# A change to a kernel

A Trainium2 kernel in raw Bass. Each change is traced through the code before it is run; then its result is given, and at the end why.

## The inputs

From the reference program:

~~~python
D_MODEL = 1024
BATCH = 1
SEQ = 512
DEPTH = 2
DEC_BATCH = 8
DEC_SEQ = 4
PAST_LEN = 4096
PAGE_SIZE = 128
GDN_HEADS = 4
GDN_DK = 128
GDN_DV = 128
GLA_HEADS = 4
GLA_DK = 64
GLA_DV = 128
GLA_GATE_RANK = 16
GLA_GATE_NORMALIZER = 16.0
SSD_HEADS = 8
SSD_HEADDIM = 64
SSD_GROUPS = 2
SSD_DSTATE = 128
CONV_WIDTH = 4
CHUNK = 64
D_FF = 2816
N_BRANCHES = 3
NORM_EPS = 1e-6
GDN_QK = GDN_HEADS * GDN_DK
GDN_V = GDN_HEADS * GDN_DV
GDN_CONV_DIM = 2 * GDN_QK + GDN_V
GLA_QK = GLA_HEADS * GLA_DK
GLA_V = GLA_HEADS * GLA_DV
SSD_INNER = SSD_HEADS * SSD_HEADDIM
SSD_BC = SSD_GROUPS * SSD_DSTATE
SSD_CONV_DIM = SSD_INNER + 2 * SSD_BC
IN_SIZES = (GDN_CONV_DIM, GDN_V, GDN_HEADS, GDN_HEADS,
            GLA_QK, GLA_QK, GLA_V, GLA_V, GLA_GATE_RANK,
            SSD_INNER, SSD_CONV_DIM, SSD_HEADS,
            N_BRANCHES * D_MODEL)
D_IN = sum(IN_SIZES)
kernel_name = 'hybrid_gdn_gla_ssd_macaron_step'
~~~

The reference program's inputs, by name, type and shape:

~~~text
x_prompt: float32 [1, 512, 1024]
x_sample: float32 [8, 4, 1024]
state_gdn_conv: float32 [2, 8, 3, 1536]
state_gdn: float32 [2, 8, 4, 128, 128]
state_gla: float32 [2, 8, 4, 64, 128]
state_ssd_conv: float32 [2, 8, 3, 1024]
state_ssd: float32 [2, 8, 8, 64, 128]
ffn1_norm_pre: float32 [2, 1024]
ffn1_norm_post: float32 [2, 1024]
ffn1_w_gate: float32 [2, 1024, 2816]
ffn1_w_up: float32 [2, 1024, 2816]
ffn1_w_down: float32 [2, 2816, 1024]
mix_norm_pre: float32 [2, 1024]
mix_norm_post: float32 [2, 1024]
w_in: float32 [2, 1024, 8224]
b_merge: float32 [2, 3, 1024]
gdn_conv_w: float32 [2, 1536, 4]
gdn_A_log: float32 [2, 4]
gdn_dt_bias: float32 [2, 4]
gdn_norm: float32 [2, 128]
gla_gate_up: float32 [2, 16, 256]
gla_gate_bias: float32 [2, 256]
gla_norm: float32 [2, 128]
ssd_conv_w: float32 [2, 1024, 4]
ssd_conv_b: float32 [2, 1024]
ssd_A_log: float32 [2, 8]
ssd_dt_bias: float32 [2, 8]
ssd_D: float32 [2, 8]
ssd_norm: float32 [2, 512]
w_br_gdn: float32 [2, 512, 1024]
w_br_gla: float32 [2, 512, 1024]
w_br_ssd: float32 [2, 512, 1024]
w_out: float32 [2, 1024, 1024]
ffn2_norm_pre: float32 [2, 1024]
ffn2_norm_post: float32 [2, 1024]
ffn2_w_gate: float32 [2, 1024, 2816]
ffn2_w_up: float32 [2, 1024, 2816]
ffn2_w_down: float32 [2, 2816, 1024]
~~~

## The kernel

This version passes the check below. Parts that the changes do not touch are left out, as marked.

~~~python
from contextlib import ExitStack
from itertools import chain, product as product_of
import concourse.bass as bass
import numpy as np
from concourse import mybir
P = 128
D_MODEL, DEPTH, D_FF = 1024, 2, 2816
SEQ, DEC_BATCH, DEC_SEQ = 512, 8, 4
SAMPLE = DEC_BATCH * DEC_SEQ
T = SEQ + SAMPLE
HALF = T // 2
KD = D_MODEL // P
KF = D_FF // P
EPS = 1e-6
C = 128
CHUNKS = SEQ // C
STEPS = CHUNKS + 1
HEADS = 4
SSD_HEADS = 8
GDN_SCALE, GLA_SCALE = 128 ** -0.5, 64 ** -0.5
# ... lines 21 to 23 left out
GQ, GK, GV, GZ = 0, 4, 8, 12
LQ, LK, LV, LG = 16, 18, 20, 24
SZ, SX, SB, SC = 28, 32, 36, 38
SMALL = 40
TILES = 41
CONV_TILES = 20
ROW_A, ROW_B, ROW_DT, ROW_R = 0, 32, 64, 96
# ... lines 31 to 35 left out
IDENT, TRI, REV, MASK = 0, 128, 256, 384
ONES = MASK + LEVELS * 128
TRI_S, REV_S, ROWS, EPSC, EPSROW = ONES + 128, ONES + 160, ONES + 192, ONES + 208, ONES + 209
CAUSAL, CAUSAL_S = ONES + 212, ONES + 340
NCONST = ONES + 372
B = 64
# ... lines 42 to 44 left out
FFN_BLOCKS = UPS + DOWNS
B_FFN1, B_PROJ = 0, FFN_BLOCKS
# ... lines 47 to 49 left out
BLOCKS = B_FFN2 + FFN_BLOCKS
# ... lines 51 to 56 stand in the diff
LN_EXP = "natural_log_exp_and_others"
# ... lines 58 to 63 left out
        self.layer, self.n, self.states, self.levels = layer, n, states, levels
        self.cols = cols
        self.prompt = states == 1
        self.once = layer * STEPS + c
# ... lines 68 to 76 left out
def steps_of(layer):
    return [prompt_step(layer, c) for c in range(CHUNKS)] + [sample_step(layer)]
# ... lines 79 to 95 stand in the diff
FIRST = 0
# ... lines 97 to 101 left out
def branch_of(prompt, sample, steps):
    return chain(*(prompt(step) for step in steps[:CHUNKS]), sample(steps[CHUNKS]))
def together(order, **stages):
    for name in order:
        next(stages[name])
    for rest in stages.values():
        assert next(rest, "through") == "through"
def trunk(nc, io):
    ctx = ExitStack()
    with ctx:
        base = -(-nc.sbuf_base // 64) * 64
        def at(name, offset, shape, dt=F32):
            return nc.alloc_sbuf_tensor_at(name, shape, dt, offset=base + offset)
        def sem(name):
            return ctx.enter_context(nc.semaphore(name))
        TB = T * 4
# ... lines 118 to 124 left out
        RING = place[0]
# ... lines 126 to 128 left out
        cst = put("cst", [P, NCONST])
# ... lines 130 to 138 left out
        R = place[0]
        assert base + R + 68 * TB <= nc.sbuf_usable_end, (base + R + 68 * TB, nc.sbuf_usable_end)
        def row(name, r, shape, dt=F32, more=0):
            return at(name, R + r * TB + more, shape, dt)
        hh, hl = row("hh", 0, [P, KD, T], F32R), row("hl", 8, [P, KD, T], F32R)
        ah, al = row("ah", 16, [P, KF, T], F32R), row("al", 38, [P, KF, T], F32R)
        f = row("f", 60, [P, KD, T])
        hf = row("hf", 60, [P, KD, T])
        sq = row("sq", 0, [P, KD, T])
# ... lines 148 to 153 left out
        proj = row("proj", 16, [P, TILES, T])
# ... lines 155 to 160 left out
        cs_s = row("cs_s", 66, [P, CONV_TILES, DEC_BATCH, 3], more=256)
# ... lines 162 to 179 stand in the diff
        (xb, aab), (xtb, xo), (ppb, aax) = (half_slots(s, 9 + i) for i, s in enumerate(
            (("xb", "aab"), ("xtb", "xo"), ("ppb", "aax"))))
        g_skq = work("g_skq", 13, 2)
# ... lines 183 to 189 stand in the diff
            vt=at("t_vt", RING + 26624, [P, 512]),
# ... lines 191 to 194 left out
            att=at("t_att", RING + 30976, [P, HEADS * SAMPLE]),
            rc=at("t_rc", R + 58 * TB, [P, SAMPLE]), vc=at("t_vc", R + 58 * TB + 128, [P, 4 * SAMPLE]),
            z=at("t_z", R + 58 * TB + 1024, [P, 256]))
        F0, W0 = R + 60 * TB, RING + 24576
        gla_prompt = dict(
            dl=at("l_dl", F0, [P, LEVELS, 256]),
# ... lines 201 to 207 stand in the diff
            **{n: at(f"s_{n}", RING + 16384 + 2048 * i, [P, 512]) for i, n in enumerate("xd xe s bt".split())})
# ... lines 209 to 216 left out
        V, Z = (GV, LV, SX), (GZ, LG, SZ)
# ... lines 218 to 221 left out
        norm_places = [[at(f"n_{s}{i}", RING + p, [P, 512]) for s, p in zip(("sq", "rs", "nt"), places)]
# ... lines 223 to 229 stand in the diff
        ones = cst[:, ONES:ONES + P]
        epsc = cst[:, EPSC:EPSC + 1]
# ... lines 232 to 234 left out
        def batches(ap, k):
            return ap.rearrange("p (k b t) -> p k b t", k=k, t=DEC_SEQ)
        def wide_batches(ap, k):
            return ap.rearrange("p (k j s) -> p k j s", k=k, s=32)[:, :, :, 0:DEC_SEQ]
        def narrow_batches(ap, i):
            return ap[:, :, i * 16:(i + 1) * 16].rearrange("p k (j t) -> p k j t", t=DEC_SEQ)
        def tokens(b):
            return slice(DEC_SEQ * b, DEC_SEQ * (b + 1))
        def group(b, rows=DEC_SEQ):
            return slice(32 * (b % 4), 32 * (b % 4) + rows)
        def pair(slot):
            return ps[:, 2 * slot:2 * slot + 2, 0:HALF]
        def halves(ap):
            return ap.rearrange("p (a t) -> p a t", a=2)
# ... lines 249 to 259 left out
        ah_done, al_done = sem("ah_done"), sem("al_done")
        out_done = sem("out_done")
        evict_done, small_done = sem("evict_done"), sem("small_done")
# ... lines 263 to 271 stand in the diff
        s_ = {s: sem("s_" + s) for s in (
            "bc d dx sa st tr ea ce att xd xe bt y yo yc su sm s mp skc wide").split()}
        zeroed = sem("zeroed")
        st_in = [sem(f"st_in{b}") for b in range(3)]
        st_prompt, st_out = sem("st_prompt"), sem("st_out")
# ... lines 277 to 286 left out
        def value(eng, v):
            if not isinstance(v, int):
                eng.compute_val(v)
                eng.wait_ge(started, 1)
            return v
        def further(eng, v):
            if not isinstance(v, int):
                eng.compute_val(v)
                eng.wait_ge(loaded, 48)
            return v
# ... lines 297 to 354 left out
                       lambda j: tiles("narrow", layer)[:, 2 * j:2 * j + 2, :])
# ... lines 356 to 408 left out
        def _(pe):
# ... lines 410 to 425 left out
            def product(layer, first, i, j, per, slot, nk, moving, start=True, stop=True, ready=None, ahead=False):
                pe.wait_ge(lo_done, value(pe, layer * BLOCKS + i * per + (first + j + 1 + RAW)))
                products(j, slot, range(nk), moving, start, stop, ready, ahead).then_inc(blk_done, 1)
# ... lines 429 to 470 left out
            def ffn(layer, which, first):
# ... lines 472 to 498 left out
                def ready(k):
                    if k in (0, KF - 2):
                        pe.wait_ge(al_done, value(pe, layer * (2 * KF) + (which * KF + KF - (0 if k else 2))))
# ... lines 502 to 548 stand in the diff
                def through_state(bank, h, src):
# ... lines 550 to 621 left out
# ... lines 622 to 643 stand in the diff
# ... lines 644 to 856 left out
# ... lines 857 to 868 stand in the diff
# ... lines 869 to 1001 left out
# ... lines 1002 to 1007 stand in the diff
                for j in range(4):
# ... lines 1009 to 1021 stand in the diff
# ... lines 1022 to 1046 left out
        def _(act):
# ... lines 1048 to 1080 left out
            def ffn(layer, which, first):
# ... lines 1082 to 1089 left out
                                       ACT.Copy).then_inc(ah_done, 1)
# ... lines 1091 to 1119 stand in the diff
                act.activation(eg[:, 0:4 * n], ps[:, 2, 0:4 * n], ACT.Exp).then_inc(g_["eg"], 1)
# ... lines 1121 to 1128 left out
                for l in range(BLOCK_LEVELS):
                    act.wait_ge(g_["p"], value(act, step.solve + l + 1))
                    r = slice(0 if l < BLOCK_LEVELS - 1 else B, P)
                    act.activation(ppb[r, :], ps[r, 0, 0:HEADS * B], ACT.Copy).then_inc(g_["pc"], 1)
                    if l == 0:
# ... lines 1134 to 1140 stand in the diff
                act.wait_ge(g_["up"], value(act, o + 1))
                act.activation(uu[0:n, :], ps[0:n, 1, :], ACT.Copy).then_inc(g_["u"], 1)
# ... lines 1143 to 1145 left out
            def gdn_sample(step):
                n, o = step.n, step.once
                def decay(*of):
                    for b in of:
                        for h in range(HEADS):
# ... lines 1151 to 1156 stand in the diff
                act.wait_ge(g_["d"], value(act, o + 1))
                act.activation(dd[0:n, 0:4 * n], dd[0:n, 0:4 * n], ACT.Exp).then_inc(g_["dx"], 1)
# ... lines 1159 to 1374 left out
            def project(layer):
                def block_in(i, first, j):
                    act.wait_ge(blk_done, value(act, layer * BLOCKS + i * 4 + (B_PROJ + 4 + 4 * first + j + 1 + SPLIT)))
# ... lines 1378 to 1401 left out
                def direct_group(i, first, tile, func):
                    for j in range(4):
                        block_in(i, first, j)
                        act.activation(proj[:, bass.ds(i * 4 + (tile + j), 1), :].rearrange("p k (a t) -> p (k a) t", a=2),
                                       pair(j), func).then_inc(evict_done, 1)
                act.wait_ge(blk_done, value(act, layer * BLOCKS + (B_PROJ + 4 + SPLIT)))
                act.activation(halves(proj[:, SMALL, :]), pair(0), ACT.Copy).then_inc(small_done, 1)
                act.wait_ge(cs_loaded, value(act, layer * 16 + 16))
# ... lines 1410 to 1422 stand in the diff
                act.wait_ge(narrow["dve"], value(act, layer * 4 + 1))
# ... lines 1424 to 1430 left out
            for layer in range(DEPTH):
# ... lines 1432 to 1435 left out
                act.dma_start(cs_in[:, :, :, :].rearrange("p t b c -> p (t b c)"),
# ... lines 1437 to 1444 stand in the diff
                for i in range(KD // 2):
                    for u in range(6):
# ... lines 1447 to 1449 left out
                        act.activation(sg[:, u % 2, :], sg[:, u % 2, :], ACT.Sigmoid,
                                       bias=bm[:, u % 3 * 2 + u // 3:u % 3 * 2 + u // 3 + 1]).then_inc(sg_done, 1)
# ... lines 1452 to 1458 left out
        def _(dve):
# ... lines 1460 to 1529 left out
            def project(layer):
                def conv_group(i, first, number):
# ... lines 1532 to 1536 left out
                    for j in range(4):
# ... lines 1538 to 1550 left out
                        dve.tensor_copy(cs_s[:, tile, :, :].rearrange("p k b c -> p (k b) c"),
                                        pad[:, j, 3 + SEQ:PADW].rearrange("p (b s) -> p b s", s=3 + DEC_SEQ)
                                        [:, :, DEC_SEQ:]).then_inc(conv_done, 1)
# ... lines 1554 to 1559 stand in the diff
            def narrow_columns(layer):
                dve.wait_ge(small_done, value(dve, layer + 1))
                dve.wait_ge(narrow["act"], further(dve, layer * 5 + 1))
# ... lines 1563 to 1573 left out
            def view(a, k):
                return a.rearrange("p (k t) -> p k t", k=k)
            def over(a, k):
                n, m = a.shape
                return a.rearrange("p (k t) -> p k t", k=1).to_broadcast([n, k, m])
            def each(a, m):
                n, k = a.shape
# ... lines 1581 to 1615 stand in the diff
                n, w = step.n, HEADS * step.n
# ... lines 1617 to 1624 left out
                dve.tensor_tensor(att[0:n, 0:w], kq, dd[0:n, 0:w], MULT).then_inc(g_["at"], 1)
                dve.wait_ge(g_["at"], value(dve, o + 1))
                dve.tensor_tensor(aa[0:n, 0:w], spread_b[0:n, 0:w], aa[0:n, 0:w], MULT).then_inc(g_["atb"], 1)
# ... lines 1628 to 1635 left out
            def blocks_and_levels(step):
# ... lines 1637 to 1643 left out
                dve.tensor_tensor(aa[:, :], ps[:, 0, 0:w], dd[:, 0:w], MULT).then_inc(g_["at"], 1)
# ... lines 1645 to 1654 left out
                dve.tensor_tensor(att[:, 0:w], ps[:, 1, 0:w], dd[:, 0:w], MULT).then_inc(g_["cx"], 1)
# ... lines 1656 to 1668 stand in the diff
                dve.wait_ge(g_["sk"], value(dve, o + 1))
                dve.tensor_tensor(view(rt[:, 0:w], 4), proj[:, GV:GV + 4, step.cols], view(ps[:, 3, 0:w], 4), SUB).then_inc(g_["rt"], 1)
# ... lines 1671 to 1681 left out
                    dve.tensor_tensor(xb[:, :], xb[:, :], ps[:, 1, 0:HEADS * B], SUB).then_inc(g_["xx"], 1)
# ... lines 1683 to 1697 left out
# ... lines 1698 to 1711 stand in the diff
# ... lines 1712 to 1715 left out
# ... lines 1716 to 1722 stand in the diff
                yield
                dve.wait_ge(g_["kt"], value(dve, o + 1))
# ... lines 1725 to 1731 left out
                dve.tensor_tensor(proj[:, GV:GV + 4, step.cols], view(qo[:, :], 4), view(ps[:, 3, 0:w], 4), ADD).then_inc(g_["oc"], 1)
# ... lines 1733 to 1747 left out
                dve.tensor_copy(L["rc"][96:128, 0:n], proj[96:128, SMALL, step.cols]).then_inc(l_["rc"], 1)
# ... lines 1749 to 1801 left out
                dve.tensor_tensor(L["kd"][:, 0:w], L["ks"][:, 0:w], L["er"][:, 0:w], MULT).then_inc(l_["qe"], 1)
# ... lines 1803 to 1859 left out
            def decay_matrices(step, S, spread_dt):
                n, o = step.n, step.once
                dve.wait_ge(s_["bc"], value(dve, o + 1))
# ... lines 1863 to 1869 stand in the diff
# ... lines 1870 to 1875 left out
                for g in range(2):
                    c = slice(4 * g * n, 4 * (g + 1) * n)
                    last = dve.tensor_tensor(view(S["ce"][:, c], 4), view(S["ea"][:, c], 4), over(S["xbc"][:, (6 + g) * n:(7 + g) * n], 4), MULT)
# ... lines 1879 to 1888 stand in the diff
                    c = slice(4 * g * n, 4 * (g + 1) * n)
                    last = dve.tensor_tensor(view(S["dd"][0:n, c], 4), view(S["dd"][0:n, c], 4), over(ps[0:n, 7, g * n:(g + 1) * n], 4), MULT)
# ... lines 1891 to 1905 left out
            def ssd_sample(step):
# ... lines 1907 to 1912 left out
                for g in range(2):
                    c = S["xbc"][:, (6 + g) * n:(7 + g) * n].rearrange("p (k b t) -> p k b t", k=1, t=DEC_SEQ).to_broadcast([P, 2, DEC_BATCH, DEC_SEQ])
                    for e in range(2):
                        last = dve.tensor_tensor(by_head[:, 2 * g:2 * g + 2, :, e, :],
                                                 batches(S["ea"][:, 0:SSD_HEADS * n], SSD_HEADS)[:, 4 * g + e:4 * g + 4:2], c, MULT)
# ... lines 1918 to 1924 stand in the diff
                    last = dve.tensor_tensor(view(S["dd"][0:n, c], 4), view(S["dd"][0:n, c], 4), over(ps[0:n, 7, g * n:(g + 1) * n], 4), MULT)
                last.then_inc(s_["att"], 1)
# ... lines 1927 to 2000 left out
            def sample_norm(step):
# ... lines 2002 to 2007 stand in the diff
                dve.wait_ge(n_["rs"], q)
# ... lines 2009 to 2034 left out
            for layer in range(DEPTH):
# ... lines 2036 to 2039 left out
                ffn(layer, 0, B_FFN1, F1POST, None)
# ... lines 2041 to 2051 stand in the diff
                for i in range(KD // 2):
# ... lines 2053 to 2085 left out
    tokens = np.concatenate([a["x_prompt"].reshape(SEQ, D_MODEL), a["x_sample"].reshape(SAMPLE, D_MODEL)])
# ... lines 2087 to 2103 left out
    out["narrow"] = tiles(small)
    gate = tiles(w[:, :, COLS["gate"]:]).reshape(DEPTH, 3, KD, P, D_MODEL)
    gate = gate.transpose(0, 2, 1, 3, 4).reshape(DEPTH * 24, P, D_MODEL)
    br = np.stack([tiles(a["w_br_" + s]).reshape(DEPTH, KD, P, 512) for s in ("gdn", "gla", "ssd")], 2)
# ... lines 2108 to 2131 left out
    cst = np.zeros((P, NCONST), np.float32)
# ... lines 2133 to 2144 left out
    for at_, r in enumerate((*range(ROW_A, ROW_A + 4), *range(ROW_B, ROW_B + 4), *range(ROW_DT, ROW_DT + 8))):
# ... lines 2146 to 2152 left out
    rows = np.arange(P)[:, None] % B
# ... lines 2154 to 2176 left out
        gdn = r[f"out_{k}_gdn"].reshape(DEPTH, P, nb, HEADS, P).transpose(0, 2, 3, 1, 4)
# ... lines 2178 to 2192 left out
~~~

## The check

Each version is built for the chip and then run in the instruction-level simulator with its race detector on. The run must end, and the outputs must be finite and agree with the reference within bounds. A version can fail by a data race, a semaphore race, a deadlock, NaN or inf, wrong values, a read of memory that it has not written, or a refusal by the build. The simulator fills memory that was never written with NaN and refuses most reads of bytes that still belong to an earlier tile.

## Change 1, to the kernel above

~~~diff
--- before.py
+++ after.py
@@ -51,6 +51,8 @@
 RAW, SPLIT = 4, 2
 DOWN_K = (8, 8, 6)
 assert all(b % RAW == 0 for b in (B_PROJ, B_MERGE, B_OUT, B_FFN2, BLOCKS))
+GATES = 12
+KEYS = 8
 F32, F32R, U32 = mybir.dt.float32, mybir.dt.float32r, mybir.dt.uint32
 ACT, ALU = mybir.ActivationFunctionType, mybir.AluOpType
 MULT, ADD, SUB, MIN, MAX = ALU.mult, ALU.add, ALU.subtract, ALU.min, ALU.max
@@ -79,17 +81,17 @@
 def sample_step(layer):
     return Step(layer, SAMPLE, DEC_BATCH, SAMPLE_LEVELS, slice(SEQ, T), CHUNKS)
 TENSOR_ORDER = (
-    "clclclggllgslggslgsglgslgslgslglglglglgggnnnnnnnnnnnnclclclggllgslggslgsglgslgslgslglglglglgggnn"
-    "nnnnnnnnnnclclclggllgslggslgsglgslgslgslglglglglgggnnnnnnnnnnnnclclclggllgslggslgsglgslgslgslglg"
-    "lglglgggnnnnnnnnnnnnclclclglglglglsgslsgslsgslgglgshlgshlgshlgshnhnhnhnh")
+    "lllggllgslggslgsglgslgslgslglglglglgggnnnnnnnnnnnnlllggllgslggslgsglgslgslgslglglglglgggnnnnnnnn"
+    "nnnnlllggllgslggslgsglgslgslgslglglglglgggnnnnnnnnnnnnlllggllgslggslgsglgslgslgslglglglglgggnnnn"
+    "nnnnnnnnlllgglglglglsgslsgslsgslgglgshlgshlgshlgshnhnhnhnh")
 SCALAR_ORDER = (
-    "clclclggllgslggslgsglgslgslgslglglglglgggnnnnnnnnnnnnclclclggllgslggslgsglgslgslgslglglglglgggnn"
-    "nnnnnnnnnnclclclggllgslggslgsglgslgslgslglglglglgggnnnnnnnnnnnnclclclggllgslggslgsglgslgslgslglg"
-    "lglglgggnnnnnnnnnnnnclclclglglglglsgslsgslsgslgglgshlgshlgshlgshnhnhnhnh")
+    "lllggllgslggslgsglgslgslgslglglglglgggnnnnnnnnnnnnlllggllgslggslgsglgslgslgslglglglglgggnnnnnnnn"
+    "nnnnlllggllgslggslgsglgslgslgslglglglglgggnnnnnnnnnnnnlllggllgslggslgsglgslgslgslglglglglgggnnnn"
+    "nnnnnnnnlllgglglglglsgslsgslsgslgglgshlgshlgshlgshnhnhnhnh")
 VECTOR_ORDER = (
-    "clclclggllgslggslgsglgslgslgslglglglglgggnnnnnnnnnnnnclclclggllgslggslgsglgslgslgslglglglglgggnn"
-    "nnnnnnnnnnclclclggllgslggslgsglgslgslgslglglglglgggnnnnnnnnnnnnclclclggllgslggslgsglgslgslgslglg"
-    "lglglgggnnnnnnnnnnnnclclclglglglglsgslsgslsgslgglgshlgshlgshlgshnhnhnhnh")
+    "lllggllgslggslgsglgslgslgslglglglglgggnnnnnnnnnnnnlllggllgslggslgsglgslgslgslglglglglgggnnnnnnnn"
+    "nnnnlllggllgslggslgsglgslgslgslglglglglgggnnnnnnnnnnnnlllggllgslggslgsglgslgslgslglglglglgggnnnn"
+    "nnnnnnnnlllgglglglglsgslsgslsgslgglgshlgshlgshlgshnhnhnhnh")
 BRANCHES = 3
 MERGES = 3 * KD
 NORMS = CHUNKS * BRANCHES + 1
@@ -162,18 +164,28 @@
         assert 4 * 4 * PADW <= 5 * TB and 2 * 4 * PADW <= 3 * TB
         sp, se, sl = (row(s, 16 + SX + i, [P, T]) for i, s in enumerate(("sp", "se", "sl")))
         cm = at("cm", RSTD_POST, [P, T])
-        cc, tm, gc = (row(s, 57, [P, P], more=512 * i) for i, s in enumerate(("cc", "tm", "gc")))
-        br, rg = (row(s, 59, [P, P], more=512 * i) for i, s in enumerate(("br", "rg")))
+        tm_all = row("tm_all", 57, [P, CHUNKS * P])
+        tms = row("tms", 59, [P, P], more=1216)
+        gc, rg = (row(s, 59, [P, n, GATES], more=m) for s, n, m in (("gc", CHUNKS + 1, 1728), ("rg", CHUNKS, 1968)))
+        assert 1968 + 4 * CHUNKS * GATES <= TB
+        gate_rows = ((0, slice(ROW_A, ROW_A + 4)), (4, slice(ROW_DT, ROW_DT + 8)))
+        def tm_of(step):
+            return tm_all[:, step.c * P:(step.c + 1) * P] if step.prompt else tms
+        def key_squares(t):
+            return proj[:, (GZ if t < 4 else LG) + t % 4, :]
+        def keys_of(step):
+            return proj[:, GK:GK + 4, step.cols]
+        def queries_of(step):
+            return proj[:, GQ:GQ + 4, step.cols]
         states = row("states", 60, [P, DEC_BATCH, 512])
         blk = row("blk", 57, [P, BLOCK_LEVELS + 1, B], more=2048)
         def work(name, k, units=1, dt=F32):
             return at(name, R + 2048 * k, [P, 512 * units], dt)
-        (kn, qn, _, _, eg, dd, aa, att, al_, xx, xt, pp, rt, rr, uu, kd, gs) = (
+        (bx, _, _, _, eg, dd, aa, att, al_, xx, xt, pp, rt, rr, uu, kd, gs) = (
             work(f"g{i}", i) for i in range(17))
         kqg = at("kqg", R + 2048 * 2, [P, 2, 512])
         kg, qg = kqg[:, 0, :], kqg[:, 1, :]
         kqs = at("kqs", R + 2048 * 2, [P, 2 * HEADS * SAMPLE])
-        sq8, rs8 = work("sq8", 0, 2), work("rs8", 5, 2)
         def half_slots(names, k):
             return (at(s, R + 2048 * k + 1024 * i, [P, HEADS * B]) for i, s in enumerate(names))
         al2 = tuple(half_slots(("al_even", "al_odd"), 8))
@@ -183,7 +195,6 @@
         qo = at("g_qo", R + 2048 * 12 + 1024, [P, P])
         rgt = at("rgt", R + 59 * TB + 512, [P, 2, 72])
         dtt, xsc = (at(s, R + 59 * TB + 1088 + 64 * i, [P, 2, 8]) for i, s in enumerate(("dtt", "xsc")))
-        bx = at("bx", RING + 13312, [P, 512])
         kd_b, u_b = proj[:, SB:SB + 2, 0:512], proj[:, SC:SC + 2, 0:512]
         gla_places = dict(
             {n: at(f"t_{n}", RING + 17408 + 1024 * i, [P, 256]) for i, n in enumerate("gk a".split())},
@@ -201,7 +212,7 @@
             **{n: at(f"l_{n}", F0 + 7168 + 2048 * i, [P, 512]) for i, n in enumerate(("att", "vc", "vt"))},
             **{n: at(f"l_{n}", F0 + 13312 + 1024 * i, [P, 256]) for i, n in enumerate("z a gk bt".split())},
             **{n: at(f"l_{n}", W0 + 1024 * i, [P, 256]) for i, n in enumerate("eb er qs qe kd ks kt s".split())},
-            rc=at("l_rc", R + 57 * TB + 1536, [P, P]))
+            rc=at("l_rc", R + 59 * TB, [P, P]))
         ls = gla_prompt["s"]
         ssd_prompt = dict(
             {n: at(f"s_{n}", RING + 4096 * i, [P, 1024]) for i, n in enumerate("xbc ea dd ce".split())},
@@ -223,7 +234,7 @@
                        for i, places in enumerate(((4096, 6144, 8192), (10240, 0, 2048)))]
         nsq_s = at("nsq_s", RSTD_POST, [P, 3 * 4 * SAMPLE])
         nrs_s = row("nrs_s", 57, [P, 10 * SAMPLE])
-        nt_s = row("nt_s", 59, [P, 3 * 4 * SAMPLE])
+        nt_s = at("nt_s", RING + 20480, [P, 3 * 4 * SAMPLE])
         sg, mt_, mac = row("sg", 60, [P, 2, T]), row("mt", 62, [P, 1, T]), row("mac", 63, [P, 2, T])
         ps = ctx.enter_context(nc.psum_tensor("ps", [P, 8, 512], F32))
         ident, tri, rev = (cst[:, a:a + P] for a in (IDENT, TRI, REV))
@@ -263,9 +274,10 @@
         tap, conv_done, csil_done = (sem(s) for s in ("tap", "conv_done", "csil_done"))
         cs_loaded, side_moved, cw_ready = sem("cs_loaded"), sem("side_moved"), sem("cw_ready")
         narrow = {s: sem("n_" + s) for s in ("act", "dve")}
-        both = {s: sem("r_" + s) for s in "cc tmp tm cum rg br".split()}
+        gate_ = {s: sem("r_" + s) for s in "tr tm cum gc row br rg".split()}
+        key_ = {s: sem("k_" + s) for s in "sq ss ln rs n".split()}
         g_ = {s: sem("g_" + s) for s in (
-            "xx qx xtt bc d dx brb sq ss ln rs qk kk kt eg kg at atb xi kd al p pc q x "
+            "xx qx xtt bc d dx kk kt eg kg at atb xi kd al p pc q x "
             "tb cx sk rt rtt r up u o oc su sm s bx mp ma sa").split()}
         l_ = {s: sem("l_" + s) for s in (
             "rc z zt a g1 gk b bt qk qe dl d1 d2 ml at cp vc vtp vt kdp kt o oc su sm s mp ma sa").split()}
@@ -502,47 +514,27 @@
                     if k == 0:
                         pe.wait_ge(sil_done, further(pe, layer * (2 * KF) + (which * KF + KF - 1 + 2)))
                 reduce_out(layer, 4 * which + 1, first + UPS, DOWN_K, lambda k: (ah[:, k, :], al[:, k, :]), ready)
-            def common(step):
-                n = step.n
-                tri_n, rev_n = (tri, rev) if step.prompt else (
-                    cst[:, TRI_S:TRI_S + 32], cst[:, REV_S:REV_S + 32])
-                pe.wait_ge(both["cc"], value(pe, step.once + 1))
-                pe.transpose(ps[0:n, 2, 0:P], cc[:, 0:n], ident).then_inc(both["tmp"], 1)
-                yield
-                pe.wait_ge(both["tm"], value(pe, step.once + 1))
-                pe.matmul(ps[0:n, 3, 0:P], tri_n[0:n, 0:n], tm[0:n, :], start=True, stop=True)
-                pe.matmul(ps[0:n, 3, P:2 * P], rev_n[0:n, 0:n], tm[0:n, :], start=True, stop=True)
-                pe.matmul(ps[:, 3, 2 * P:2 * P + n], tm[0:n, :], tri_n[0:n, 0:n], start=True, stop=True).then_inc(both["cum"], 1)
-                pe.wait_ge(g_["sq"], value(pe, step.once + 1))
-                w = 8 * n
-                for b in range(-(-w // 512)):
-                    c = min(512, w)
-                    last = pe.matmul(ps[:, b, 0:c], ones, sq8[:, b * 512:b * 512 + c], start=True, stop=True)
-                last.then_inc(g_["ss"], 1)
-                yield
-                yield
-            def spread(bank, off, rowi, n):
-                return pe.matmul(ps[:, bank, off:off + n], cst[:, IDENT + rowi:IDENT + rowi + 1].to_broadcast([P, P]),
-                                 br[:, 0:n], start=True, stop=True)
+            def spread(bank, off, rowi, step):
+                return pe.matmul(ps[:, bank, off:off + step.n], cst[:, IDENT + rowi:IDENT + rowi + 1].to_broadcast([P, P]),
+                                 cm[:, step.cols], start=True, stop=True)
             def gdn(step):
                 n, o = step.n, step.once
-                pe.wait_ge(g_["brb"], value(pe, o + 1))
-                pe.wait_ge(both["rg"], further(pe, o + 1))
-                for h in range(HEADS):
-                    spread(2, h * n, ROW_A + h, n)
-                for h in range(HEADS):
-                    last = spread(3, h * n, ROW_B + h, n)
+                pe.wait_ge(g_["oc"], o + 1)
+                pe.wait_ge(g_["s"], o + 1)
+                for h in range(HEADS):
+                    spread(2, h * n, ROW_A + h, step)
+                for h in range(HEADS):
+                    last = spread(3, h * n, ROW_B + h, step)
                 last.then_inc(g_["bc"], 1)
                 yield
-                pe.wait_ge(g_["qk"], value(pe, o + 1))
-                for h in range(HEADS):
-                    k_, q_ = kn[:, h * n:(h + 1) * n], qn[:, h * n:(h + 1) * n]
+                for h in range(HEADS):
+                    k_, q_ = keys_of(step)[:, h, :], queries_of(step)[:, h, :]
                     pe.matmul(ps[0:n, 0, h * n:(h + 1) * n], k_, k_, start=True, stop=True)
                     last = pe.matmul(ps[0:n, 1, h * n:(h + 1) * n], k_, q_, start=True, stop=True)
                 last.then_inc(g_["kk"], 1)
                 pe.wait_ge(g_["d"], value(pe, o + 1))
                 for h in range(HEADS):
-                    last = pe.transpose(ps[0:n, 2, h * P:(h + 1) * P], kn[:, h * n:(h + 1) * n], ident)
+                    last = pe.transpose(ps[0:n, 2, h * P:(h + 1) * P], keys_of(step)[:, h, :], ident)
                 last.then_inc(g_["kt"], 1)
                 yield
                 yield
@@ -622,22 +614,24 @@
                 yield
             def gdn_sample(step):
                 n, o = step.n, step.once
+                yield
                 pe.wait_ge(g_["bx"], value(pe, step.layer + 1))
-                pe.wait_ge(both["rg"], further(pe, o + 1))
+                pe.wait_ge(g_["oc"], o + 1)
+                pe.wait_ge(g_["s"], o + 1)
                 pe.matmul(ps[:, 2, 0:2 * HEADS * n], ones, bx[:, 0:2 * HEADS * n], start=True, stop=True).then_inc(g_["bc"], 1)
                 yield
-                pe.wait_ge(g_["qk"], value(pe, o + 1))
                 for h in range(HEADS):
                     c = slice(h * n, (h + 1) * n)
-                    pe.matmul(ps[0:n, 0, c], kn[:, c], kn[:, c], start=True, stop=True)
-                    last = pe.matmul(ps[0:n, 0, HEADS * n + h * n:HEADS * n + (h + 1) * n], kn[:, c], qn[:, c], start=True, stop=True)
+                    k_, q_ = keys_of(step)[:, h, :], queries_of(step)[:, h, :]
+                    pe.matmul(ps[0:n, 0, c], k_, k_, start=True, stop=True)
+                    last = pe.matmul(ps[0:n, 0, HEADS * n + h * n:HEADS * n + (h + 1) * n], k_, q_, start=True, stop=True)
                 last.then_inc(g_["kk"], 1)
                 for i in range(2):
                     for b in range(4 * i, 4 * i + 4):
                         pe.matmul(ps[group(b), 1, i * 80:i * 80 + 72], cst[0:n, REV_S + DEC_SEQ * b:REV_S + DEC_SEQ * (b + 1)],
-                                  tm[0:n, 0:72], start=True, stop=True)
+                                  tms[0:n, 0:72], start=True, stop=True)
                     for b in range(4 * i, 4 * i + 4):
-                        last = pe.matmul(ps[group(b), 1, i * 80 + 72:i * 80 + 80], ident[0:n, tokens(b)], tm[0:n, 96:104],
+                        last = pe.matmul(ps[group(b), 1, i * 80 + 72:i * 80 + 80], ident[0:n, tokens(b)], tms[0:n, 96:104],
                                          start=True, stop=True)
                 last.then_inc(g_["mp"], 1)
                 yield
@@ -857,12 +851,10 @@
             def ssd(step):
                 n, o = step.n, step.once
                 S = ssd_prompt
-                pe.wait_ge(both["br"], value(pe, o + 1))
-                pe.wait_ge(g_["brb"], further(pe, o + 1))
                 if step.c:
                     pe.wait_ge(n_["ln"], step.layer * NORMS + BRANCHES * step.c)
                 for h in range(SSD_HEADS):
-                    last = spread(6 + h // 4, h % 4 * n, ROW_DT + h, n)
+                    last = spread(6 + h // 4, h % 4 * n, ROW_DT + h, step)
                 last.then_inc(s_["bc"], 1)
                 yield
                 pe.wait_ge(s_["st"], value(pe, o + 1))
@@ -1002,6 +994,31 @@
             def split_turns():
                 for k in range(KD):
                     yield
+            def key_sums(layer, t):
+                slot = (t + 2) % 4
+                pe.wait_ge(key_["sq"], layer * KEYS + t + 1)
+                pe.wait_ge(evict_done, layer * 40 + 12 + t + 3)
+                for h in range(2):
+                    last = pe.matmul(ps[:, 2 * slot + h, 0:HALF], ones, key_squares(t)[:, h * HALF:(h + 1) * HALF], start=True, stop=True)
+                last.then_inc(key_["ss"], 1)
+            def token_rows(layer):
+                pe.wait_ge(narrow["dve"], layer * 4 + 4)
+                pe.wait_ge(narrow["act"], layer * 5 + 5)
+                pe.wait_ge(evict_done, layer * 40 + 32 + 3)
+                for c in range(CHUNKS):
+                    pe.transpose(ps[:, 4, c * P:(c + 1) * P], cm[:, c * P:(c + 1) * P], ident)
+                pe.transpose(ps[0:SAMPLE, 5, 0:P], cm[:, SEQ:T], ident).then_inc(gate_["tr"], 1)
+            def running_sums(layer):
+                pe.wait_ge(evict_done, layer * 40 + 32 + 5)
+                pe.matmul(ps[:, 0, :], tri, tm_all[:, :], start=True, stop=True)
+                pe.matmul(ps[:, 1, :], rev, tm_all[:, :], start=True, stop=True).then_inc(gate_["cum"], 1)
+            def sum_rows(layer):
+                tri_s = cst[0:SAMPLE, TRI_S:TRI_S + SAMPLE]
+                pe.wait_ge(evict_done, layer * 40 + 36 + 3)
+                for c in range(CHUNKS):
+                    pe.matmul(ps[:, 4, c * P:(c + 1) * P], tm_all[:, c * P:(c + 1) * P], tri, start=True, stop=True)
+                pe.matmul(ps[0:SAMPLE, 5, 0:P], tri_s, tms[0:SAMPLE, :], start=True, stop=True)
+                pe.matmul(ps[:, 5, P:P + SAMPLE], tms[0:SAMPLE, :], tri_s, start=True, stop=True).then_inc(gate_["row"], 1)
             for layer in range(DEPTH):
                 ffn(layer, 0, B_FFN1)
                 pre_stats(layer, 2)
@@ -1009,13 +1026,40 @@
                     product(layer, B_PROJ, 0, j, 4, 0, 2, lambda k: h_tiles(2 * j + k), j == 0, j == 3,
                             ready=lambda k: h_split(layer, 1)(2 * j + k))
                 pe.wait_ge(small_done, value(pe, layer + 1))
-                with pe.Fori(0, 10) as i:
+                def window(i, j):
+                    pe.wait_ge(evict_done, value(pe, layer * 40 + i * 4 + (j + 1)))
+                    product(layer, B_PROJ + 4, i, j, 4, j, KD, h_tiles)
+                with pe.Fori(0, 3) as i:
                     for j in range(4):
-                        pe.wait_ge(evict_done, value(pe, layer * 40 + i * 4 + (j + 1)))
-                        product(layer, B_PROJ + 4, i, j, 4, j, KD, h_tiles)
+                        window(i, j)
+                for t in range(KEYS + 2):
+                    if t >= 2:
+                        pe.wait_ge(key_["ln"], layer * KEYS + t - 1)
+                    window(3 + t // 4, t % 4)
+                    if t < KEYS:
+                        key_sums(layer, t)
+                for j in (2, 3):
+                    window(5, j)
+                with pe.Fori(6, 8) as i:
+                    for j in range(4):
+                        window(i, j)
+                window(8, 0)
+                token_rows(layer)
+                window(8, 1)
+                pe.wait_ge(gate_["tm"], layer + 1)
+                window(8, 2)
+                running_sums(layer)
+                window(8, 3)
+                pe.wait_ge(gate_["gc"], layer + 1)
+                window(9, 0)
+                sum_rows(layer)
+                window(9, 1)
+                pe.wait_ge(gate_["br"], layer + 1)
+                window(9, 2)
+                window(9, 3)
                 pe.wait_ge(evict_done, value(pe, layer * 40 + 44))
                 steps = steps_of(layer)
-                together(TENSOR_ORDER, c=branch_of(common, common, steps), g=branch_of(gdn, gdn_sample, steps),
+                together(TENSOR_ORDER, g=branch_of(gdn, gdn_sample, steps),
                          l=branch_of(gla, gla_sample, steps), s=branch_of(ssd, ssd_sample, steps),
                          n=norms_of(norm, steps, sample_norm), h=split_turns())
                 for e in (g_, l_, s_):
@@ -1091,29 +1135,6 @@
                 reduce_out(layer, 4 * which + 1, first + UPS, 3)
             def view(a, k, n):
                 return a[:, 0:k * n].rearrange("p (k t) -> p k t", k=k)
-            def common(step):
-                n, o = step.n, step.once
-                act.wait_ge(g_["oc"], value(act, o + 1))
-                act.activation(view(sq8, 8, n), proj[:, GQ:GQ + 8, step.cols], ACT.Square).then_inc(g_["sq"], 1)
-                act.wait_ge(both["tmp"], value(act, o + 1))
-                act.activation(tm[0:n, :], ps[0:n, 2, 0:P], ACT.Copy).then_inc(both["tm"], 1)
-                yield
-                act.wait_ge(both["cum"], value(act, o + 1))
-                act.activation(br[:, 0:n], ps[:, 3, 2 * P:2 * P + n], ACT.Copy).then_inc(both["br"], 1)
-                copied = act.activation(gc[0:n, :], ps[0:n, 3, 0:P], ACT.Copy)
-                if not step.prompt:
-                    copied.then_inc(both["rg"], 1)
-                if step.prompt:
-                    act.activation(rg[0:n, ROW_A:ROW_A + 4], ps[0:n, 3, P + ROW_A:P + ROW_A + 4], ACT.Exp)
-                    act.activation(rg[0:n, ROW_DT:ROW_DT + 8], ps[0:n, 3, P + ROW_DT:P + ROW_DT + 8], ACT.Exp).then_inc(both["rg"], 1)
-                yield
-                act.wait_ge(g_["ss"], value(act, o + 1))
-                w = min(512, 8 * n)
-                act.activation(rs8[:, 0:8 * n].rearrange("p (b c) -> p b c", c=w), ps[:, 0:8 * n // w, 0:w], ACT.Ln,
-                               bias=epsc).then_inc(g_["ln"], 1)
-                act.wait_ge(g_["ln"], value(act, o + 1))
-                act.activation(rs8[:, 0:8 * n], rs8[:, 0:8 * n], ACT.Exp, scale=-0.5).then_inc(g_["rs"], 1)
-                yield
             def gdn(step):
                 n, o = step.n, step.once
                 act.wait_ge(g_["bc"], value(act, o + 1))
@@ -1134,7 +1155,7 @@
                         act.wait_ge(g_["rtt"], value(act, o + 1))
                         for h in range(HEADS):
                             last = act.activation(rr[:, h * P:(h + 1) * P], ps[:, 3, h * P:(h + 1) * P], ACT.Copy,
-                                                  scale=tm[:, ROW_B + h:ROW_B + h + 1])
+                                                  scale=tm_of(step)[:, ROW_B + h:ROW_B + h + 1])
                         last.then_inc(g_["r"], 1)
                     yield
                     yield
@@ -1151,6 +1172,7 @@
                             s, c = states[:, b, h * P:(h + 1) * P], h * n + DEC_SEQ * b + 3
                             last = act.activation(s, s, ACT.Copy, scale=eg[:, c:c + 1])
                         last.then_inc(g_["sm"], 1)
+                yield
                 act.wait_ge(g_["bc"], value(act, o + 1))
                 act.activation(eg[:, 0:4 * n], ps[:, 2, 0:4 * n], ACT.Exp).then_inc(g_["eg"], 1)
                 yield
@@ -1410,13 +1432,50 @@
                 act.wait_ge(hl_ready, value(act, layer * (4 * KD) + 2 * KD))
                 with act.Fori(0, 3) as i:
                     conv_group(i, 0, GQ, 0)
-                with act.Fori(0, 2) as i:
-                    direct_group(i, 3, LQ, ACT.Copy)
+                act.preload_act_table_set(LN_EXP)
+                act.wait_ge(csil_done, layer * CONV_TILES + KEYS + 2)
+                def square(t):
+                    act.activation(key_squares(t), proj[:, GQ + t, :], ACT.Square).then_inc(key_["sq"], 1)
+                for t in range(2):
+                    square(t)
+                for t in range(KEYS):
+                    block_in(0, 3, t)
+                    act.activation(halves(proj[:, LQ + t, :]), pair(t % 4), ACT.Copy).then_inc(evict_done, 1)
+                    act.wait_ge(key_["ss"], layer * KEYS + t + 1)
+                    act.activation(halves(key_squares(t)), pair((t + 2) % 4), ACT.Ln, bias=epsc).then_inc(key_["ln"], 1)
+                    act.wait_ge(key_["ln"], layer * KEYS + t + 1)
+                    act.activation(key_squares(t), key_squares(t), ACT.Exp, scale=-0.5).then_inc(key_["rs"], 1)
+                    if t + 2 < KEYS:
+                        square(t + 2)
                 narrow_columns(layer)
                 with act.Fori(0, 2) as i:
                     conv_group(i, 5, SX, 12)
-                for group, tile in ((7, GZ), (8, LG), (9, SZ)):
-                    direct_group(0, group, tile, ACT.Silu)
+                act.wait_ge(key_["n"], layer * KEYS + KEYS)
+                direct_group(0, 7, GZ, ACT.Silu)
+                for t in range(8):
+                    block_in(0, 8, t)
+                    act.activation(halves(proj[:, LG + t, :]), pair(t % 4), ACT.Silu).then_inc(evict_done, 1)
+                    if t == 0:
+                        act.wait_ge(gate_["tr"], layer + 1)
+                        act.activation(tm_all[:, :], ps[:, 4, :], ACT.Copy)
+                        act.activation(tms[0:SAMPLE, :], ps[0:SAMPLE, 5, 0:P], ACT.Copy).then_inc(gate_["tm"], 1)
+                    elif t == 2:
+                        act.wait_ge(gate_["cum"], layer + 1)
+                        for dst, bank in ((gc, 0), (rg, 1)):
+                            for at_, rows in gate_rows:
+                                m = rows.stop - rows.start
+                                last = act.activation(dst[:, 0:CHUNKS, at_:at_ + m],
+                                                      ps[:, bank, :].rearrange("p (c r) -> p c r", r=P)[:, :, rows], ACT.Copy)
+                        last.then_inc(gate_["gc"], 1)
+                    elif t == 4:
+                        act.wait_ge(gate_["row"], layer + 1)
+                        for r in (slice(0, 32), slice(64, P)):
+                            act.activation(cm[r, 0:SEQ], ps[r, 4, :], ACT.Copy)
+                            act.activation(cm[r, SEQ:T], ps[r, 5, P:P + SAMPLE], ACT.Copy)
+                        for at_, rows in gate_rows:
+                            m = rows.stop - rows.start
+                            last = act.activation(gc[0:SAMPLE, CHUNKS, at_:at_ + m], ps[0:SAMPLE, 5, rows], ACT.Copy)
+                        last.then_inc(gate_["br"], 1)
             def narrow_columns(layer):
                 act.preload_act_table_set(LN_EXP)
                 act.activation(nega[:, :], prm[:, ALOG:ALOG + 1], ACT.Exp).then_inc(narrow["act"], 1)
@@ -1437,8 +1496,10 @@
                               io["in_conv"][bass.ds(layer, 1)].rearrange("a p n -> (a p) n")).then_inc(cs_loaded, 16)
                 project(layer)
                 act.preload_act_table_set(LN_EXP)
+                act.wait_ge(gate_["gc"], layer + 1)
+                act.activation(rg[:, :, :], rg[:, :, :], ACT.Exp).then_inc(gate_["rg"], 1)
                 steps = steps_of(layer)
-                together(SCALAR_ORDER, c=branch_of(common, common, steps), g=branch_of(gdn, gdn_sample, steps),
+                together(SCALAR_ORDER, g=branch_of(gdn, gdn_sample, steps),
                          l=branch_of(gla, gla_sample, steps), s=branch_of(ssd, ssd_sample, steps),
                          n=norms_of(norm, steps, sample_norm), h=merge_split(steps[CHUNKS]))
                 act.wait_ge(st_out, layer * 48 + 48)
@@ -1554,6 +1615,10 @@
                 dve.memset(pad[:, :, 0:3], 0.0)
                 with dve.Fori(0, 3) as i:
                     conv_group(i, 0, 0)
+                for t in range(KEYS):
+                    dve.wait_ge(key_["rs"], layer * KEYS + t + 1)
+                    dve.scalar_tensor_tensor(out=proj[:, GQ + t, :], in0=proj[:, GQ + t, :], scalar=GDN_SCALE if t < 4 else 1.0,
+                                             in1=key_squares(t), op0=MULT, op1=MULT).then_inc(key_["n"], 1)
                 narrow_columns(layer)
                 with dve.Fori(0, 2) as i:
                     conv_group(i, 5, 12)
@@ -1581,35 +1646,14 @@
                 return a.rearrange("p (k t) -> p k t", t=1).to_broadcast([n, k, m])
             def causal_of(step):
                 return cst[:, CAUSAL:CAUSAL + P] if step.prompt else cst[0:SAMPLE, CAUSAL_S:CAUSAL_S + SAMPLE]
-            def common(step):
-                n, o = step.n, step.once
-                dve.wait_ge(g_["oc"], value(dve, o + 1))
-                dve.wait_ge(g_["s"], further(dve, o + 1))
-                dve.wait_ge(s_["s"], further(dve, o + 1))
-                dve.wait_ge(s_["yc"], further(dve, o + 1))
-                dve.tensor_copy(cc[:, 0:n], cm[:, step.cols]).then_inc(both["cc"], 1)
-                yield
-                yield
-                dve.wait_ge(both["br"], value(dve, o + 1))
-                dve.wait_ge(both["cc"], further(dve, o + 1))
-                dve.tensor_copy(br[32:64, 0:n], cc[32:64, 0:n]).then_inc(g_["brb"], 1)
-                if not step.prompt:
-                    dve.wait_ge(g_["brb"], value(dve, o + 1))
-                    dve.tensor_tensor(view(bx[:, 0:16 * n], 16), over(br[:, 0:n], 16), each(cst[:, ROWS:ROWS + 16], n), MULT).then_inc(g_["bx"], 1)
-                yield
-            def keys_and_decays(step, spread_a):
+            def decays(step, spread_a):
                 n, o = step.n, step.once
                 w = HEADS * n
-                dve.wait_ge(g_["rs"], value(dve, o + 1))
-                dve.tensor_tensor(view(kn[:, 0:w], 4), proj[:, GK:GK + 4, step.cols], view(rs8[:, w:2 * w], 4), MULT)
-                dve.scalar_tensor_tensor(out=view(qn[:, 0:w], 4), in0=proj[:, GQ:GQ + 4, step.cols], scalar=GDN_SCALE,
-                                         in1=view(rs8[:, 0:w], 4), op0=MULT, op1=MULT).then_inc(g_["qk"], 1)
                 dve.wait_ge(g_["bc"], value(dve, o + 1))
                 dve.wait_ge(g_["eg"], further(dve, o + 1))
-                dve.wait_ge(g_["qk"], further(dve, o + 1))
                 for h in range(HEADS):
                     last = dve.scalar_tensor_tensor(out=dd[0:n, h * n:(h + 1) * n], in0=spread_a[0:n, h * n:(h + 1) * n],
-                                                    scalar=gc[0:n, ROW_A + h:ROW_A + h + 1], in1=causal_of(step),
+                                                    scalar=gc[0:n, step.c, h:h + 1], in1=causal_of(step),
                                                     op0=SUB, op1=MIN)
                 last.then_inc(g_["d"], 1)
             def level(step, l):
@@ -1656,13 +1700,12 @@
             def gdn(step):
                 n, o = step.n, step.once
                 w = HEADS * n
-                keys_and_decays(step, ps[:, 2, :])
-                yield
-                dve.wait_ge(g_["qk"], value(dve, o + 1))
-                dve.tensor_tensor(kg[:, 0:w], kn[:, 0:w], eg[:, 0:w], MULT)
-                dve.tensor_tensor(qg[:, 0:w], qn[:, 0:w], eg[:, 0:w], MULT).then_inc(g_["kg"], 1)
+                decays(step, ps[:, 2, :])
+                yield
+                dve.tensor_tensor(view(kg[:, 0:w], 4), keys_of(step), view(eg[:, 0:w], 4), MULT)
+                dve.tensor_tensor(view(qg[:, 0:w], 4), queries_of(step), view(eg[:, 0:w], 4), MULT).then_inc(g_["kg"], 1)
                 dve.wait_ge(g_["kt"], value(dve, o + 1))
-                dve.tensor_tensor(view(kd[0:n, :], 4), view(ps[0:n, 2, :], 4), each(rg[0:n, ROW_A:ROW_A + 4], P), MULT).then_inc(g_["kd"], 1)
+                dve.tensor_tensor(view(kd[0:n, :], 4), view(ps[0:n, 2, :], 4), each(rg[:, step.c, 0:4], P), MULT).then_inc(g_["kd"], 1)
                 yield
                 blocks_and_levels(step)
                 yield
@@ -1698,14 +1741,15 @@
             def gdn_sample(step):
                 n, o = step.n, step.once
                 w = HEADS * n
-                keys_and_decays(step, ps[:, 2, 0:w])
-                yield
-                dve.wait_ge(g_["qk"], value(dve, o + 1))
+                dve.tensor_tensor(view(bx[:, 0:16 * n], 16), over(cm[:, step.cols], 16), each(cst[:, ROWS:ROWS + 16], n), MULT).then_inc(g_["bx"], 1)
+                yield
+                decays(step, ps[:, 2, 0:w])
+                yield
                 by_key = kqs[:, :].rearrange("p (h b e t) -> p h b e t", h=HEADS, b=DEC_BATCH, e=2)
-                for e, src in enumerate((kn, qn)):
-                    last = dve.tensor_tensor(by_key[:, :, :, e, :], batches(src[:, 0:w], HEADS), batches(eg[:, 0:w], HEADS), MULT)
+                for e, src in enumerate((keys_of(step), queries_of(step))):
+                    last = dve.tensor_tensor(by_key[:, :, :, e, :], src.rearrange("p h (b t) -> p h b t", t=DEC_SEQ), batches(eg[:, 0:w], HEADS), MULT)
                 for i in range(2):
-                    last = dve.tensor_copy(wide_batches(kd_b[:, i, :], HEADS), narrow_batches(view(kn[:, 0:w], 4), i))
+                    last = dve.tensor_copy(wide_batches(kd_b[:, i, :], HEADS), narrow_batches(keys_of(step), i))
                 last.then_inc(g_["kg"], 1)
                 yield
                 first_levels(step, ps[0:n, 0, 0:w], ps[0:n, 0, w:2 * w], ps[:, 2, w:2 * w])
@@ -1716,7 +1760,7 @@
                 dve.wait_ge(g_["x"], further(dve, step.level + 1))
                 dve.tensor_tensor(xt[0:n, 0:w], xt[0:n, 0:w], ps[0:n, 1, w:2 * w], SUB).then_inc(g_["x"], 1)
                 dve.wait_ge(g_["x"], value(dve, step.level + 2))
-                dve.tensor_tensor(view(xt[0:n, 0:w], 4), view(xt[0:n, 0:w], 4), each(tm[0:n, ROW_B:ROW_B + 4], n), MULT).then_inc(g_["tb"], 1)
+                dve.tensor_tensor(view(xt[0:n, 0:w], 4), view(xt[0:n, 0:w], 4), each(tms[0:n, ROW_B:ROW_B + 4], n), MULT).then_inc(g_["tb"], 1)
                 dve.wait_ge(g_["mp"], value(dve, step.layer * 3 + 2))
                 dve.tensor_tensor(batches(rt[:, 0:w], HEADS), proj[:, GV:GV + 4, step.cols].rearrange("p h (b t) -> p h b t", t=DEC_SEQ),
                                   by_batch_of(2, HEADS, 0), SUB).then_inc(g_["rt"], 1)
@@ -1863,7 +1907,7 @@
                 dve.wait_ge(s_["ea"], further(dve, o + 1))
                 for h in range(SSD_HEADS):
                     last = dve.scalar_tensor_tensor(out=S["dd"][0:n, h * n:(h + 1) * n], in0=spread_dt(h),
-                                                    scalar=gc[0:n, ROW_DT + h:ROW_DT + h + 1], in1=causal_of(step),
+                                                    scalar=gc[0:n, step.c, 4 + h:5 + h], in1=causal_of(step),
                                                     op0=SUB, op1=MIN)
                 last.then_inc(s_["d"], 1)
             def ssd(step):
@@ -1879,10 +1923,9 @@
                 last.then_inc(s_["ce"], 1)
                 yield
                 dve.wait_ge(s_["tr"], value(dve, o + 1))
-                dve.tensor_tensor(view(S["xd"][0:n, :], 8), view(ps[0:n, 6, :], 8), each(tm[0:n, 96:104], 64), MULT).then_inc(s_["xd"], 1)
+                dve.tensor_tensor(view(S["xd"][0:n, :], 8), view(ps[0:n, 6, :], 8), each(tm_of(step)[0:n, 96:104], 64), MULT).then_inc(s_["xd"], 1)
                 dve.wait_ge(s_["xd"], value(dve, o + 1))
-                dve.wait_ge(both["rg"], further(dve, o + 1))
-                dve.tensor_tensor(view(S["xe"][0:n, :], 8), view(S["xd"][0:n, :], 8), each(rg[0:n, ROW_DT:ROW_DT + 8], 64), MULT).then_inc(s_["xe"], 1)
+                dve.tensor_tensor(view(S["xe"][0:n, :], 8), view(S["xd"][0:n, :], 8), each(rg[:, step.c, 4:12], 64), MULT).then_inc(s_["xe"], 1)
                 dve.wait_ge(s_["dx"], value(dve, o + 1))
                 dve.wait_ge(s_["bt"], further(dve, o + 1))
                 for g in range(2):
@@ -1918,7 +1961,7 @@
                 last.then_inc(s_["ce"], 1)
                 yield
                 dve.wait_ge(s_["tr"], value(dve, o + 1))
-                dve.tensor_tensor(view(S["xd"][0:n, :], 8), view(ps[0:n, 6, :], 8), each(tm[0:n, 96:104], 64), MULT).then_inc(s_["xd"], 1)
+                dve.tensor_tensor(view(S["xd"][0:n, :], 8), view(ps[0:n, 6, :], 8), each(tm_of(step)[0:n, 96:104], 64), MULT).then_inc(s_["xd"], 1)
                 dve.wait_ge(s_["dx"], value(dve, o + 1))
                 for g in range(2):
                     c = slice(4 * g * n, 4 * (g + 1) * n)
@@ -2002,6 +2045,7 @@
                 n, q = step.n, norm_number(step, 0)
                 w = 4 * n
                 dve.wait_ge(s_["yc"], step.once + 2)
+                dve.wait_ge(st_prompt, step.layer * 48 + 48)
                 gated(step)
                 yield
                 yield
@@ -2041,11 +2085,13 @@
                 pre_norm(layer, 2, 1, MPRE)
                 project(layer)
                 dve.wait_ge(evict_done, value(dve, layer * 40 + 44))
+                dve.wait_ge(gate_["br"], layer + 1)
+                dve.wait_ge(gate_["rg"], layer + 1)
                 dve.wait_ge(side_moved, value(dve, layer * 48 + 48))
                 for state in (gs, ls, ss_):
                     dve.memset(state[:, :], 0.0).then_inc(zeroed, 1)
                 steps = steps_of(layer)
-                together(VECTOR_ORDER, c=branch_of(common, common, steps), g=branch_of(gdn, gdn_sample, steps),
+                together(VECTOR_ORDER, g=branch_of(gdn, gdn_sample, steps),
                          l=branch_of(gla, gla_sample, steps), s=branch_of(ssd, ssd_sample, steps),
                          n=norms_of(norm, steps, sample_norm), h=merge_split(steps[CHUNKS]))
                 dve.wait_ge(st_out, value(dve, layer * 48 + 48))
~~~

### Trace

1. The hunks in order.
 - Constants: `GATES`, `KEYS`.
 - Order strings: every `c` is dropped, and the sample part gains one `g`.
 - Buffers: `tm_all`, `tms`, `gc` and `rg` are new shapes in rows 57 and 59. `bx` moves to slot 0, `l_rc` to row 59 and `nt_s` to `RING + 20480`.
 - Semaphores: `gate_` and `key_` replace `both` and some `g_` names.
 - PE: `common` goes, and `spread` reads `cm`. `gdn` and `gdn_sample` read `proj`. `ssd` loses two waits. Four helpers and an unrolled projection appear.
 - ACT: `common` goes, a key loop and a gate part appear, and one Exp is done over `rg`.
 - DVE: normalization in place, `decays`, new indices for `gc` and `rg`, and a `st_prompt` wait.

2. Bytes. T = 544, so TB = 2176.
 - Row 57: `tm_all` takes 0..2048, and `blk` starts at 2048.
 - Row 59: `l_rc` 0..512, `rgt` 512..1088, `dtt` and `xsc` to 1216, `tms` 1216..1728, `gc` 5*12*4 = 240 to 1968, `rg` 192 to 2160. That is inside 2176.
 - `nrs_s` takes 1280 bytes of row 57, over chunks 0 to 2 of `tm_all`, only in the sample norm. The last printed reads of those chunks are earlier, in prompt steps.

3. Projection slots. `window(i, j)` is block n = 4i+j and waits for evict n+1. The closing wait of 44 for 40 blocks fits a count that starts at 4, so the wait means block n-4 is evicted.
 - Key sums: `slot = (t + 2) % 4`, last used by n = 10+t. That needs 4+11+t = 15+t, and the code waits for 12+t+3.
 - First trip t=0: banks 4 and 5, last used by block 10, wait 15. Middle trip t=3: slot 1, block 13, wait 18. Last trip t=7: slot 1, block 17, wait 22.
 - The next user of the slot is window t+2, behind `key_["ln"]` >= t+1. For t=9 that is 8. PE and ACT stay off each other's bank.

4. Can PE and ACT block each other in that loop? ACT squares 0 and 1 first and t+2 at the end of trip t. PE's `key_sums(t)` needs square t and the eviction of block 10+t, both issued no later than ACT trip t-2. ACT trip t needs block 12+t and `ss` t+1, which PE issues without needing trip t. For t=0 the eviction is of block 10, a conv block. No cycle.

5. Gate part.
 - `token_rows` follows block 32 and writes banks 4 and 5, last used by block 30: it needs 35, and the wait is 32+3. Block 34 is behind `gate_["tm"]`.
 - `running_sums` writes banks 0 and 1, last used by block 32: 37 is needed and 37 is waited for. Block 36 is behind `gate_["gc"]`.
 - `sum_rows` reuses slot 2 after block 34: it needs 39, and the wait is 39. Block 38 is behind `gate_["br"]`.
 - ACT serves these after evicting blocks 32, 34 and 36, each already issued by PE. This also runs without a cycle.

6. Data of the gates. The transposes put tokens on partitions, and `tri` and `rev` over 512 columns give running sums per chunk in one bank each. `tm_all` chunk transposed times `tri` gives rows by time, copied back to `cm` for partitions 0..32 and 64..128, so beta rows 32..64 stay. The old code restored the same rows. `gc[0:SAMPLE, CHUNKS]` is written from bank 5, and `step.c` is 4 for the sample. `rg` is read only by prompt steps. Legal: ACT and DVE read PSUM, and each output is fp32.

7. Key tiles. Squares use `GZ`+0..3 and `LG`+0..3, tiles 12..15 and 24..27. The loop's copies go to 16..23. `direct_group(0, 7, GZ` follows the wait for all eight `key_["n"]`, so DVE has finished reading both groups before Silu writes. ACT reads q and k after `csil_done` reaches 10. PE reads normalized keys after evict 44, whose last increments follow ACT's `key_["n"]` wait, so the order carries over.

8. Is ACT's `tm_all` write safe against conv scratch? The placement of `pad` is left out. The conv blocks end at 27, and their ACT consumers precede block 32 in ACT order. The deciding lines are left out.

9. Removed waits for SSD. PE dropped `brb`, which stood behind DVE's `s_["s"]` and `s_["yc"]`. Could ACT write `ea` (RING+4096..8192) while DVE still reads norm `rs` at 6144? On PE, order `lllggllgs` puts both first `g` stages ahead of the first `s`. The second waits for `g_["d"]` of the new chunk, which DVE issues after the old norms. The Trainium skill, on PSUM, says the VectorE queue is strict FIFO, but its VectorE text warns that this alone does not make a same-engine read-after-write safe. Here the later increment reaches another engine through a semaphore attached to the instruction. Banks 6 and 7 are covered by the same link, plus `n_["ln"]`.

10. Removed waits for GDN. PE now waits `g_["oc"]` and `g_["s"]` itself before `bc`. `eg`, `dd`, `kg` and `qg` are written only after `bc` directly or through the stage before. In the sample, `kd_b` overwrites tiles SB, last read in the prompt steps by ACT's copy into `xbc`; PE waits for `s_["st"]` before `bc`, so `bc` covers it. The `rg` Exp waits for `gc`, and DVE waits for `gate_["rg"]` and `gate_["br"]` before the branches.

11. `bx` takes slot 0, where `kn` lived; no printed prompt buffer is there any more. DVE writes it in sample stage 0, and PE waits `g_["bx"]` one stage later. PE, ACT and DVE each gain exactly one yield, matching the added `g`.

12. `nt_s` at RING+20480, 1536 bytes, lies on `s_s`, the prompt SSD state (16384 + 2*2048). Its DMA out is closed by the new `dve.wait_ge(st_prompt, step.layer * 48 + 48)`. Unlike the old place this is ring space, so a merge weight written early would clash. The gate of that refill is in left-out lines, and no printed line shows the clash.

13. Weighing. The counts of slots, bytes and stages all agree, and every removed wait has a printed substitute. The riskiest new access is `nt_s` in the ring, closed against the state DMA by the `st_prompt` wait; a data race with refill is the fallback. The forecast is a pass.

Verdict before the run: it passes the check (chance of passing: 70 in 100).

### Result

The version was refused by the build.

~~~text
AssertionError: SBUF tensor rg_87 offset=211056 not aligned to 32
  line 169, in trunk: gc, rg = (row(s, 59, [P, n, GATES], more=m) for s, n, m in (("gc", CHUNKS + 1, 1728), ("rg", CHUNKS, 1968)))
  line 169, in <genexpr>: gc, rg = (row(s, 59, [P, n, GATES], more=m) for s, n, m in (("gc", CHUNKS + 1, 1728), ("rg", CHUNKS, 1968)))
  line 144, in row: return at(name, R + r * TB + more, shape, dt)
  line 116, in at: return nc.alloc_sbuf_tensor_at(name, shape, dt, offset=base + offset)
~~~

## Trying a fix

The build refuses `rg` because 211056 is not a multiple of 32. `row` adds `base`, `R`, 59 * TB and `more`. TB is 544 * 4 = 2176 = 68 * 32, so row 59 adds 128384, itself a multiple of 32. Taking that and 1968 away leaves 80704 = 2522 * 32 for `base + R`. Only 1968 is off: it is 61 * 32 + 16. Change 1 set it by packing `rg` straight behind `gc`, whose 5 * 12 * 4 = 240 bytes start at 1728. A repair needs the next aligned start inside the row: 1984, where the 192 bytes of `rg` end at exactly 2176. The assertion beside it must count from 1984 too. The other new starts, 1216 for `tms`, 1728 for `gc` and `RING + 20480`, add multiples of 32.

~~~diff
--- before.py
+++ after.py
@@ -167,6 +167,6 @@
         tm_all = row("tm_all", 57, [P, CHUNKS * P])
         tms = row("tms", 59, [P, P], more=1216)
-        gc, rg = (row(s, 59, [P, n, GATES], more=m) for s, n, m in (("gc", CHUNKS + 1, 1728), ("rg", CHUNKS, 1968)))
-        assert 1968 + 4 * CHUNKS * GATES <= TB
+        gc, rg = (row(s, 59, [P, n, GATES], more=m) for s, n, m in (("gc", CHUNKS + 1, 1728), ("rg", CHUNKS, 1984)))
+        assert 1984 + 4 * CHUNKS * GATES <= TB
         gate_rows = ((0, slice(ROW_A, ROW_A + 4)), (4, slice(ROW_DT, ROW_DT + 8)))
         def tm_of(step):
~~~

At 1984 the start of `rg` becomes 211072 = 6596 * 32, which the build takes. The assertion holds with equality, 2176 <= 2176, so `rg` stops where row 60 begins and `gc` ends 16 bytes before it. No count or order changes. The remaining risk is a fault that the refusal hid: `tm_all` written over conv scratch whose place is left out, or `nt_s` in the ring against a weight refill. A pass is still more likely than not. Chance of passing: 68 in 100.

The patched version failed with a data race.

~~~text
RaceCondition: Single-core race (core 0)
WRITE(wh_51) without proper synchronization with prior op READ(nt_s_198) which is Activation instruction #545, but this WRITE is only synchronized with Activation instructions through #541.
Prior Instruction I-21751 : ACT Activation wait:S[o_yz]>=5 out=[dt.float32@nsq_s_196_set+256:[[384, 128], [1, 128]]] in=[dt.float32@nt_s_198_set+256:[[384, 128], [1, 128]], 0, 1, 0] func=ActivationFunctionType.Square  update:S[o_sq]++1
Current Instruction I-1870 :  PL TensorScalarPtr wait:S[blk_done]>=R[Pool_tmp_1866] out=[dt.float32r@wh_51_set+1024:[[2048, 128], [1, 768]]] in=[dt.float32@raw_50_set+1024:[[4096, 128], [1, 768]], 1, 1] op0=AluOpType.mult reverse0=False op1=AluOpType.mult reverse1=False apply_transpose=False is_tensor_scalar_addr=False is_scalar_tensor_tensor=False is_tensor_tensor_scan=False negate_second_output=False  update:S[hi_done]++1
~~~

### A second try, on top of the first

The first try cured the alignment; a fault it hid now shows. ACT #545, the sample norm's Square, reads `nt_s` after `o_yz` >= 5. The Pool write into `wh`, a weight product that waits on `blk_done`, is ordered only behind ACT #541. Step 12 feared this: `nt_s` at `RING + 20480` is space that a refill of the ring takes, likely for the merge. The `st_prompt` wait orders the state DMA, not Pool. Change 1 moved `nt_s` off row 59. A repair can take it out of the ring. Row 59 from 0 again fits: its 1536 bytes cover `l_rc`, `rgt`, `dtt`, `xsc` and 320 bytes of `tms`, stopping before `gc` at 1728. DVE's own read of that part of `tms`, for `tb`, is covered by PE's wait for `g_["tb"]` and DVE's later wait for `g_["o"]`; PE's precede the first sample `mp`, which DVE waits past.

~~~diff
--- before.py
+++ after.py
@@ -235,5 +235,5 @@
         nsq_s = at("nsq_s", RSTD_POST, [P, 3 * 4 * SAMPLE])
         nrs_s = row("nrs_s", 57, [P, 10 * SAMPLE])
-        nt_s = at("nt_s", RING + 20480, [P, 3 * 4 * SAMPLE])
+        nt_s = row("nt_s", 59, [P, 3 * 4 * SAMPLE])
         sg, mt_, mac = row("sg", 60, [P, 2, T]), row("mt", 62, [P, 1, T]), row("mac", 63, [P, 2, T])
         ps = ctx.enter_context(nc.psum_tensor("ps", [P, 8, 512], F32))
~~~

With `nt_s` outside the ring, the Pool write no longer meets it. The new overlaps are `l_rc`, read only in prompt steps, and the head of `tms`, whose readers finish before the sample norm; `rgt`, `dtt` and `xsc` lay under `nt_s` in the passing kernel too. The `st_prompt` wait stays and was already met in this run. What remains is a left-out reader of `l_rc` or a later fault in layer 1, which seems unlikely. Chance of passing: 86 in 100.

The patched version passed the check.

The second run confirms that nothing the check tests is still at fault; the patched version was not run on a chip. Moving `nt_s` out of the ring cures the race and gives up only that part of the change. The purpose "likely for the merge" is a guess at left-out lines. The `st_prompt` wait stays, though `nt_s` no longer lies on `s_s`. Ordering the refill behind the sample norm, in left-out lines, would be another repair.

## Why change 1 failed

Two rules decide the case. As this kernel calls it, the builder takes a hand-placed SBUF tensor only at an offset that is a multiple of 32; the message states it. Before the change the printed tensors of rows 57 and 59 started at multiples of 32 past a row start: `dtt` and `xsc` at 1088 and 1152, the others at multiples of 512.

The second rule is that a buffer placed in the ring needs an order between its last reader and whichever engine next fills those bytes. The race detector reports the missing one, between ACT's read of `nt_s` and a Pool write into `wh`. A wait of DVE on `st_prompt` orders only the earlier user of the bytes, the state DMA, ahead of `nt_s`; it says nothing about the later one. Before the change `nt_s` stood in row 59, outside the ring, so the Pool write could run ahead of the sample norm without meeting it.

On a chip. The build refuses this version, so no program exists and nothing reaches a chip.

The trace in hindsight. Step 2 went wrong. It wrote "`gc` 5*12*4 = 240 to 1968, `rg` 192 to 2160. That is inside 2176", testing overlap and room but never alignment, and so took any free byte as a legal start. Dividing each start by 32 would have set one apart from its neighbours.

Step 12 came close to the second fault. It named the clash with an early weight write, found no printed line that shows it and left it open. Step 13 then called `nt_s` "closed against the state DMA by the `st_prompt` wait" and kept the refill as a fallback. The first try's run showed that the fallback was real. A wait on the previous user of the bytes was weighed as if it also covered the next one; no printed line made the refill wait for the sample norm, and that absence should have weighed against a pass.

Step 13's "The counts of slots, bytes and stages all agree" rests on the gap in step 2. The block and eviction counts of steps 3 and 5 hold on a recount.

To carry over. When a change packs hand-placed SBUF tensors behind one another, check each new start offset against the builder's 32-byte alignment as well as for overlap and room, especially after a tensor whose size, like 240 bytes, is not a multiple of 32. When it moves a buffer into shared space such as a ring, look for the order on both sides: behind the previous user, and ahead of the next writer.
